# A change to a kernel

A Trainium2 kernel in Tile. Each change is traced through the code before it is run; then its result is given, and at the end why.

## The inputs

From the reference program:

~~~python
D_MODEL = 2048
BATCH = 1
SEQ = 256
DEPTH = 1
LRU_WIDTH = D_MODEL
LRU_HEADS = 16
LRU_HEAD_DIM = LRU_WIDTH // LRU_HEADS
CONV_W = 4
LRU_C = 8.0
HEAD_DIM = 128
N_Q_HEADS = 16
N_KV_HEADS = 4
GQA_GROUP = N_Q_HEADS // N_KV_HEADS
WINDOW = 128
ATTN_WIDTH = N_Q_HEADS * HEAD_DIM
KV_WIDTH = N_KV_HEADS * HEAD_DIM
N_BRANCHES = 2
C_IN = 2 * LRU_WIDTH + ATTN_WIDTH + 2 * KV_WIDTH + N_BRANCHES * D_MODEL
SPLITS = tuple(np.cumsum([LRU_WIDTH, LRU_WIDTH, ATTN_WIDTH, KV_WIDTH, KV_WIDTH]).tolist())
FFN_HIDDEN = int(math.ceil(8 * D_MODEL / 3 / 256) * 256)
N_MOD = 6
EPS = 1e-6
kernel_name = "hybrid_rglru_swa_sink_adaln_block"
_drawn_inputs = setup_inputs
def setup_inputs(seed: int = 0) -> dict:
    key = jax.random.key(seed)
    ks = jax.random.split(key, 24)
    f32 = jnp.float32
    def nrm(k, shape, scale):
        return jax.random.normal(k, shape, f32) * scale
    a0 = jax.random.uniform(ks[11], (DEPTH, LRU_WIDTH), f32, 0.9, 0.999)
    p0 = a0 ** (1.0 / LRU_C)
    lru_lambda = jnp.log(p0) - jnp.log1p(-p0)
    return {
        "x": nrm(ks[0], (BATCH, SEQ, D_MODEL), 1.0),
        "c": nrm(ks[1], (BATCH, D_MODEL), 1.0),
        "ada_w": nrm(ks[2], (DEPTH, D_MODEL, N_MOD * D_MODEL), D_MODEL ** -0.5),
        "ada_b": nrm(ks[3], (DEPTH, N_MOD * D_MODEL), 0.01),
        "norm1_g": 1.0 + nrm(ks[4], (DEPTH, D_MODEL), 0.02),
        "w_in": nrm(ks[5], (DEPTH, D_MODEL, C_IN), D_MODEL ** -0.5),
        "b_in": nrm(ks[6], (DEPTH, C_IN), 0.01),
        "conv_w": nrm(ks[7], (DEPTH, CONV_W, LRU_WIDTH), CONV_W ** -0.5),
        "conv_b": nrm(ks[8], (DEPTH, LRU_WIDTH), 0.01),
        "lru_wa": nrm(ks[9], (DEPTH, LRU_HEADS, LRU_HEAD_DIM, LRU_HEAD_DIM), LRU_HEAD_DIM ** -0.5),
        "lru_ba": nrm(ks[10], (DEPTH, LRU_WIDTH), 0.01),
        "lru_wx": nrm(ks[12], (DEPTH, LRU_HEADS, LRU_HEAD_DIM, LRU_HEAD_DIM), LRU_HEAD_DIM ** -0.5),
        "lru_bx": nrm(ks[13], (DEPTH, LRU_WIDTH), 0.01),
        "lru_lambda": lru_lambda,
        "sinks": nrm(ks[14], (DEPTH, N_Q_HEADS), 0.5),
        "w_lru_out": nrm(ks[15], (DEPTH, LRU_WIDTH, D_MODEL), LRU_WIDTH ** -0.5),
        "w_attn_out": nrm(ks[16], (DEPTH, ATTN_WIDTH, D_MODEL), ATTN_WIDTH ** -0.5),
        "w_o": nrm(ks[17], (DEPTH, D_MODEL, D_MODEL), D_MODEL ** -0.5),
        "norm2_g": 1.0 + nrm(ks[18], (DEPTH, D_MODEL), 0.02),
        "w_ffn_in": nrm(ks[19], (DEPTH, D_MODEL, 2 * FFN_HIDDEN), D_MODEL ** -0.5),
        "w_ffn_out": nrm(ks[20], (DEPTH, FFN_HIDDEN, D_MODEL), FFN_HIDDEN ** -0.5),
        "final_g": 1.0 + nrm(ks[21], (D_MODEL,), 0.02),
    }
def setup_inputs(seed=0):
    import zlib
    import numpy as np
    out = dict(_drawn_inputs(seed))
    spreads = {}
    factors = {'ada_b': 2.782,
     'norm1_g': 4.259,
     'b_in': 4.816,
     'conv_b': 5.821,
     'lru_ba': 40.35,
     'lru_bx': 27.97,
     'sinks': 7.97,
     'norm2_g': 4.583,
     'final_g': 7.701}
    for name, (base, spread) in spreads.items():
        noise = np.random.default_rng([zlib.crc32(name.encode()), seed]).standard_normal(out[name].shape)
        drawn = base * np.exp(spread * noise) if base else spread * noise
        out[name] = __import__('jax').numpy.asarray(drawn.astype(out[name].dtype))
    for name, factor in factors.items():
        out[name] = (out[name] * factor).astype(out[name].dtype)
    return out
~~~

## The kernel

This version passes the check below. Parts that the changes do not touch are left out, as marked.

~~~python
import math
from bisect import bisect_left
from contextlib import ExitStack
import concourse.bass as bass
import concourse.tile as tile
from concourse import mybir
from concourse.masks import make_identity
from concourse._compat import with_exitstack
F32 = mybir.dt.float32
F32R = mybir.dt.float32r
AF = mybir.ActivationFunctionType
ALU = mybir.AluOpType
AX = mybir.AxisListType
PSUM = bass.MemoryType.PSUM
P = 128
D = 2048
S = 256
NK = D // P
HID = 5632
NH = HID // P
EPS = 1e-6
NEG = -1.0e30
QK = 128 ** -0.5
CH = 1024
V_C, V_N1, V_N2 = 0, 16, 32
V_BIN = 48
V_CW = V_BIN + 88
V_CB = V_CW + 64
V_BA, V_BX, V_LAM = V_CB + 16, V_CB + 32, V_CB + 48
V_ADA = V_CB + 64
V_SINK = V_ADA + 96
NV = V_SINK + 16
SL_U, SL_LG, SL_Q, SL_K, SL_V, SL_GL, SL_GA = 0, 4, 8, 12, 13, 14, 18
ADA_T = (0, 1, 2, 3, 4, 5)
AHEAD, N_HI, N_LO, N_ADA, N_B4 = 6, 4, 3, 2, 25
N_H, N_C = 8, 2
N_K = 1
N_WARM = (6, 15, 5)
N_WARM_2 = (2, 5)
N_PIECES, N_F, K_FIRST = 3, 4, 2
H_0 = 2.0
H_US = 0.07
AHEAD_T = 2.5
SLACK = (2.5, 3.0, 4.0, 2.0, 1.5)
HOLD = 4
LATE = 1.0
LOW = 1.0
T_START = (31.0, 33.0)
N_MADE, N_HOLD = 5, 4
T_SUM = (27.0, 18.5)
FETCHES = ((-3, 0, "g2"), (-1, 0, 0), (1, 0, 1)), ((-11, 1, "g2"), (-9, 1, 0), (-7, 1, 1), (-3, 1, "fg"))
SEVEN = tuple(range(2, 36, 4))
SEVEN_1 = (4, 6, 10, 12)
SEVEN_O = (0, 2, 4, 6)
def _order(text):
    order = []
    for word in text.split():
        ks, kind = word[1:].split("."), word[0]
        order += [
            (int(k), n) for k in ks
            for n in {"7": ("u", "v"), "u": ("u",), "v": ("v",), "b": (0, 1), "l": (0,), "r": (1,)}[kind]
        ]
    return order
ORDER_O = _order("b0.8 72.4.6 b10.12.14"), _order("l8.10 70 l12 72.4 l14.6 r8.10.12.14.6")
SLAB_G = 4
ORDER_1 = _order("l0.2 r0.2 b6.8.10.12 74 b14"), _order("b0.2 74.6 b8 710.12 b14")
TURNS = "PP" + "uPvPP" + "uPvuPvP" * 4 + "P" + "PPPPPPPP", "PP" + "uPvPP" + "uPvuPvP" * 4 + "P"
EARLY = NH - 2 * N_HOLD
N_SPARE = 5
T_PE, T_DVE, T_ACT, T_DMA = 2.724 / 1024, 1.13 / 1024, 0.95 / 1024, 1.46 / 1024
@with_exitstack
def hybrid_layer(
    ctx: ExitStack, tc, vecs, x_t, x_r, ada_k, ada_t, w_in, bv_row, bm_row, lru_w, w_lru, w_att, w_o,
    w_f1, w_f2a, w_f2d, w_f2b, w_f2c, fg_row, out,
):
    nc = tc.nc
    ctx.enter_context(tc.manual_schedule())
    const = ctx.enter_context(tc.tile_pool(name="const", bufs=1))
    wp = ctx.enter_context(tc.tile_pool(name="wp", bufs=1))
    bp = ctx.enter_context(tc.tile_pool(name="bp", bufs=N_B4 + N_H + N_ADA + N_C))
    sp = ctx.enter_context(tc.tile_pool(name="sp", bufs=2))
    ps = ctx.enter_context(tc.tile_pool(name="ps", bufs=8, space=PSUM))
    dp = ctx.enter_context(tc.tile_pool(name="dp", bufs=1, space=bass.MemoryType.DRAM))
    used = {"b4": 0, "m": 0}
    room = {"b4": N_B4 - 1, "m": 4}
    def free(b4=0, m=0):
        used["b4"] -= b4
        used["m"] -= m
    def b4(name, dt=F32, shape=(4, S)):
        used["b4"] += 1
        return bp.tile([P, *shape], dt, tag="b4", name=name)
    def h_tiles(name):
        ts = [bp.tile([P, 2, 2, S], F32R, tag="b4", name=f"{name}{i}") for i in range(N_H)]
        return [[ts[kt // 2][:, kt % 2, i, :] for i in range(2)] for kt in range(NK)]
    def sum_bank(name):
        return ps.tile([P, 512], F32, tag="bank", name=name)
    def wtile(name):
        return ps.tile([P, 2, S], F32, tag="bank", name=name)
    def mtile(name):
        used["m"] += 1
        return sum_bank(name)
    def f32(ap):
        return ap.bitcast(F32)
    def rows(t):
        return slice(t * P, (t + 1) * P)
    def early_root():
        nc.scalar.activation(sp.tile([P, 1], F32, tag="st", name="early"), eps_t, AF.Sqrt)
    vec = const.tile([P, NV], F32, name="vec")
    nc.sync.dma_start(vec, vecs)
    def load_x(name):
        ts = []
        for q in range(4):
            t = b4(f"{name}{q}")
            nc.sync.dma_start(t, x_t[:, 4 * q:4 * q + 4, :])
            ts.append(t)
        return ts
# ... lines 117 to 120 left out
    ones = const.tile([P, P], F32, name="ones")
    nc.vector.memset(ones, 1.0)
    eps_t = const.tile([P, 1], F32, name="eps_t")
    nc.vector.memset(eps_t, EPS)
    ident = const.tile([P, P], F32, name="ident")
    make_identity(nc, ident)
    def keep_warm(n, of_w=False):
        warm = in_rows_of(wtile("warm")) if of_w else mtile("warm")
        for _ in range(n):
            nc.tensor.matmul(warm[:, 0:P], lhsT=ones, rhs=ones, start=True, stop=True)
        free(m=0 if of_w else 1)
    keep_warm(N_WARM[0])
    cact = const.tile([P, NK], F32, name="cact")
    nc.scalar.activation(cact, vec[:, V_C:V_C + NK], AF.Silu)
    early_root()
    crow = [bp.tile([P, CH], F32, tag="b4", name=f"crow{j}") for j in range(N_C)]
    def crow_of(i):
        return crow[i // 2][:, i % 2 * 512:(i % 2 + 1) * 512]
# ... lines 139 to 147 left out
    def squares(q):
        for h in ((slice(0, 4),) if q < 3 else (slice(0, 2), slice(2, 4))):
            nc.scalar.activation(sqx[q][:, h, :], xT[q][:, h, :], AF.Square)
        a = sqx[q]
        for n in (2, 1):
            nc.vector.tensor_tensor(a[:, 0:n, :], a[:, 0:n, :], a[:, n:2 * n, :], op=ALU.add)
        if q in (1, 2):
            nc.vector.tensor_tensor(a[:, 0, :], a[:, 0, :], sqx[q - 1][:, 0, :], op=ALU.add)
    def c_rows(a, b):
        for i in range(a, b):
            nc.vector.tensor_copy(crow_of(i), c_ps[i])
            free(m=1)
# ... lines 160 to 168 left out
    def sum_first(a, b):
        for k in range(a, b):
            nc.tensor.matmul(
                sc_ps, lhsT=cact[:, k:k + 1].broadcast_to([P, P]), rhs=first[k // 8][:, k % 8, :],
                start=k == 0, stop=k == NK - 1,
            )
    clock = {"pe": 0.0, "dve": 0.0, "act": 0.0, "dma": 0.0, "more": 0.0, "slack": SLACK[0]}
    def charge(dve=0.0, act=0.0):
        clock["dve"] = max(clock["dve"], clock["pe"]) + dve
        clock["act"] = max(clock["act"], clock["pe"]) + act
    def on_pe(t):
        clock["more"] += t
    def load_time(cols):
        clock["dma"] = max(clock["dma"], clock["pe"]) + cols * T_DMA
        return clock["dma"] + 2
    posts = []
    streams = []
    sides = []
    def run_posts():
        for g in list(posts):
            try:
                charge(*next(g))
            except StopIteration:
                posts.remove(g)
    class Side:
        def __init__(self, gen, most=1):
            self.gen, self.most = gen, most
            self.cost = next(gen)
        def fits(self):
            c = self.cost
            return all(n == 0 or used[k] + n <= room[k] for k, n in zip(("b4", "m"), c[2:4])) and (len(c) < 5 or c[4]())
        def advance(self, force=False):
            if self.cost is None or not (force or self.fits()):
                return False
            charge(*self.cost[:2])
            self.cost = next(self.gen, None)
            return True
        def finish_to(self, there):
            while not there():
                assert self.advance(True)
        def finish(self, meanwhile):
            while self.cost is not None:
                if not self.advance():
                    clock["pe"] += 1
                    meanwhile()
    def run_sides(end):
        for s in sides:
            for _ in range(s.most):
                if s.cost is None:
                    break
                if max(clock["dve"], clock["pe"]) + s.cost[0] > end + clock["slack"]:
                    if s.fits():
                        return
                    break
                if max(clock["act"], clock["pe"]) + s.cost[1] > end + clock["slack"] or not s.advance():
                    break
    class Item:
        def __init__(self, src, cols, mm, post=None, keep=False, weight=1, used=None, before=()):
            self.src, self.cols, self.mm, self.post, self.keep, self.weight = src, cols, mm, post, keep, weight
            self.used, self.before = slice(*(used or (0, cols))), list(before)
            self.sums = None
    items = []
    live = {}
    at = {"fill": 0, "add": 0, "load": 0, "made": 0, "hi": 0, "lo": 0}
    def do_sum(j):
        def do(i):
            if items[i].sums is not None:
                items[i].sums[j]()
                load_time(CH)
        return do
    def do_load(i):
        src, cols = items[i].src, items[i].cols
        if callable(src):
            live[i] = [None, None, None, 0.0]
            return
        raw = wp.tile([P, CH], F32, tag="raw", name=f"raw{i}", bufs=AHEAD - 1)
        cs = items[i].used
        nc.sync.dma_start(raw[:, cs], src)
        live[i] = [raw, None, None, load_time(cs.stop - cs.start)]
    def do_made(i):
        src = items[i].src
        if callable(src):
            clock["dve"] = max(clock["dve"], live[i - 1][3])
            live[i][0], t = src(i)
            charge(t, 0)
            live[i][3] = clock["dve"]
    def do_hi(i):
        cs, keep = items[i].used, items[i].keep
        if keep:
            hi = b4(f"hi{i}", F32R, (CH,))
        else:
            hi = wp.tile([P, CH], F32R, tag="hi", name=f"hi{i}", bufs=N_HI)
        nc.scalar.copy(hi[:, cs], live[i][0][:, cs])
        clock["act"] = max(clock["act"], live[i][3])
        charge(0, (cs.stop - cs.start) * T_ACT)
        live[i][1], live[i][3] = hi, clock["act"]
    def do_lo(i):
        cs, keep = items[i].used, items[i].keep
        if keep:
            lo = b4(f"lo{i}", F32R, (CH,))
        else:
            lo = wp.tile([P, CH], F32R, tag="lo", name=f"lo{i}", bufs=N_LO)
        raw, hi = live[i][0], live[i][1]
        nc.vector.tensor_tensor(lo[:, cs], raw[:, cs], f32(hi[:, cs]), op=ALU.subtract)
        clock["dve"] = max(clock["dve"], live[i][3])
        charge((cs.stop - cs.start) * T_DVE, 0)
        live[i][2], live[i][3] = lo, clock["dve"]
    made = []
    def upto(what, fn, n):
        while at[what] < min(n, len(items)):
            fn(at[what])
            at[what] += 1
    starts = []
    def within(i, t):
        while len(starts) < len(items):
            last = items[len(starts) - 1]
            starts.append(starts[-1] + last.cols * T_PE * last.weight if starts else 0.0)
        return bisect_left(starts, starts[i] + t)
    def step(i):
        it = items[i]
        if not items[min(i + N_LO, len(items)) - 1].keep:
            run_posts()
        upto("load", do_load, i + AHEAD)
        upto("made", do_made, i + N_MADE)
        upto("hi", do_hi, i + N_HI)
        upto("lo", do_lo, i + N_LO)
        while made:
            made.pop()()
        if items[min(i + N_LO, len(items)) - 1].keep:
            run_posts()
        upto("fill", do_sum(0), within(i, T_SUM[0]))
        upto("add", do_sum(1), within(i, T_SUM[1]))
        for stage in it.before:
            charge(*stage())
        for h in streams:
            h.fetch()
        _, hi, lo, t = live.pop(i)
# ... lines 306 to 309 left out
        clock["pe"], clock["more"] = end + clock["more"], 0.0
        if it.post is not None:
            posts.append(it.post())
    def in_rows_of(bank):
        return bank.rearrange("p j n -> p (j n)")
    def mm3s(jobs):
        for ps, (ah, al), (rh, _), start, _ in jobs:
            nc.tensor.matmul(ps, lhsT=ah, rhs=rh, start=start, stop=False, skip_group_check=True)
            nc.tensor.matmul(ps, lhsT=al, rhs=rh, start=False, stop=False, skip_group_check=True)
        for ps, (ah, _), (_, rl), _, stop in jobs:
            nc.tensor.matmul(ps, lhsT=ah, rhs=rl, start=False, stop=stop, skip_group_check=True)
    def add_slab(slab, name, act, k0, k1, post, before=None, late=0):
        banks = []
        def products(a, b):
            def go(hi, lo):
                if a == k0 + late and before is not None:
                    before()
                if a == k0:
                    banks.extend(wtile(f"{name}_{k0}_{i}") for i in range(2))
                jobs = []
                for t in range(2):
                    for kt in range(a, b):
                        acts = [x[:, rows(t)] for x in act(kt)]
                        w = [x[:, (kt - a) * 512:(kt - a + 1) * 512] for x in (hi, lo)]
                        jobs.append((in_rows_of(banks[t]), acts, w, kt == k0, kt == k1 - 1))
                if b < k1:
                    mm3s(jobs)
                    return
                for t in range(2):
                    mm3s(jobs[t * (b - a):(t + 1) * (b - a)])
            return go
        for a in range(k0, k1, 2):
            b = min(a + 2, k1)
            items.append(Item(
                slab[:, a * 512:b * 512], (b - a) * 512, products(a, b), (lambda: post(banks)) if b == k1 else None,
            ))
    SUMS = 4
    FIRST, SECOND = ("p", "00", "01"), (*"qru", "10")
    def seven(loads, block, by_k, act, bank, first_of, last_of, post=None):
        got, quad = {}, []
        where = {(k, n): (k, n * 512) if by_k else (n, k * 512) for k in range(2) for n in range(2)}
        def products(*jobs):
            def go(hi, lo):
                todo = []
                for a, c0, to in jobs:
                    w = [h[:, c0:c0 + 512] for h in (hi, lo)]
                    todo.append((bank(to), act(a), w, first_of(to), last_of(to)))
                mm3s(todo)
            return go
        def fill():
            x = got["x"] = bp.tile([P, CH], F32, tag="b4", name="wx")
            for j in range(2):
                nc.gpsimd.dma_start(x[:, j * 512:(j + 1) * 512], block(0, 1))
        def add():
            for j in range(2):
                nc.gpsimd.dma_start(got["x"][:, j * 512:(j + 1) * 512], block(j, j), accum_op=ALU.add)
        def first(i):
            return got["x"], 0
        def second(i):
            def raw(*kn):
                l, c0 = where[kn]
                return live[quad[l].at][0][:, c0:c0 + 512]
            y = bp.tile([P, CH], F32, tag="b4", name="wy")
            nc.vector.tensor_tensor(y[:, 0:512], got["x"][:, 0:512], raw(1, 1), op=ALU.add)
            r10 = raw(1, 0)
            made.append(lambda: nc.vector.tensor_tensor(y[:, 512:], y[:, 0:512], r10, op=ALU.add))
            return y, 1.2
# ... lines 377 to 388 left out
    def put(half):
        for it in half:
            it.at = len(items)
            items.append(it)
    def sums_of(to, a11, a12, a21, a22):
        s1, s2, s3, s4 = (to[:, i, :] for i in range(SUMS))
        nc.vector.tensor_tensor(s1, a21, a22, op=ALU.subtract)
        nc.vector.tensor_tensor(s3, a11, a21, op=ALU.subtract)
        nc.vector.tensor_tensor(s2, s1, a11, op=ALU.subtract)
        nc.vector.tensor_tensor(s4, a12, s2, op=ALU.add)
    def add_quads(name, slabs, order, parts, sums, folded, ends):
        banks, v, halves_of = {}, [], {}
        touched = [
# ... lines 402 to 404 left out
        def bank(to):
            if to not in banks:
                banks[to] = sum_bank(f"{name}{to}")
            return banks[to]
        def first_of(to):
            new = to not in begun
            begun.add(to)
            return new
        def is_last(i):
            return lambda to: not any(to in t for t in touched[i + 1:])
# ... lines 415 to 429 left out
        def act(k):
            def of_a(a):
                if a > 2:
                    return [sums(k)[:, h, a - 3, :] for h in range(2)]
                return [h[:, rows(a // 2)] for h in parts(k + (a > 0))]
            return of_a
# ... lines 436 to 469 left out
    modc = const.tile([P, 6, NK], F32, name="modc")
    class Halves:
        def __init__(self, srcs):
            self.srcs, self.got, self.n, self.own = srcs, [], 0, 0
            self.spare, self.limit, self.ahead = lambda: False, len(srcs), AHEAD_T
        def fetch(self):
            while self.n < min(len(self.srcs), self.limit) and clock["dma"] < clock["pe"] + self.ahead:
                if self.own < N_ADA:
                    t = bp.tile([P, CH], F32, tag="b4", name=f"aw{self.n}")
# ... lines 479 to 488 left out
        def here(self):
            return bool(self.got) and self.got[0][2] < clock["pe"] + LATE
        def take(self):
            t, kind, _ = self.got.pop(0)
            if kind == "own":
                self.own -= 1
            else:
                free(b4=1)
            return t
# ... lines 498 to 520 left out
    def hact(kt):
        while kt not in h_done:
            if not hmod.advance() and not ada.advance():
                clock["pe"] += 1
                halves.fetch()
        return h[kt]
    normed = set()
    h_done = set()
    def x_norm(kt, n):
        x = xT[kt // 4][:, kt % 4:kt % 4 + n, :]
        nc.vector.tensor_tensor(x, x, rx.unsqueeze(1).broadcast_to([P, n, S]), op=ALU.mult)
        normed.update(range(kt, kt + n))
    hx = {}
    def h_f32(kt):
        tj = hx[kt] = sp.tile([P, S], F32, tag="t2", name=f"hx{kt}")
        nc.scalar.activation(
            tj, xT[kt // 4][:, kt % 4, :], AF.Identity, bias=modc[:, 0, kt:kt + 1], scale=modc[:, 1, kt:kt + 1],
        )
    def h_low(kt):
        nc.vector.tensor_tensor(h[kt][1], hx[kt], f32(h[kt][0]), op=ALU.subtract)
        h_done.add(kt)
# ... lines 542 to 562 left out
        free(b4=4)
        make_mask()
    START = [s + g for g in range(4) for s in (SL_U, SL_LG)] + [SL_K, SL_V] + list(range(SL_Q, SL_Q + 4))
    ready = set()
    acc, ga = {}, {}
    def start_post(i, s, last):
        def post(banks):
            if i == 0:
                acc[s] = b4(f"acc{s}")
            a = acc[s].rearrange("p (t a) n -> p t (a n)", t=2)
            for t in range(2):
                if i > 0 or s == SL_V:
                    nc.vector.tensor_tensor(a[:, t, :], in_rows_of(banks[t]), a[:, t, :] if i else bvb[0], op=ALU.add)
                else:
                    nc.scalar.copy(a[:, t, :], in_rows_of(banks[t]))
            yield (1.4, 0) if i > 0 or s == SL_V else (0, 1.3)
            if i == 0 and s == SL_V:
                free(b4=1)
            if not last:
                return
            if s != SL_V:
                if s not in START[-4:]:
                    yield 0, 0
                for j in range(4):
                    for t in range(2):
                        nc.tensor.transpose(banks[j // 2][:, j % 2, rows(t)], a[:, t, j * P:(j + 1) * P], ident)
                on_pe(0.87)
                for j in range(4):
                    v = V_BIN + 4 * s + j
                    nc.scalar.activation(acc[s][:, j, :], banks[j // 2][:, j % 2, :], AF.Identity, bias=vec[:, v:v + 1])
                yield 0, 1.7
            ready.add(s)
        return post
    def piece_ready(i):
        def before():
            if i == N_PIECES - 1:
                sides[:0] = mix
                halves.spare = lambda: False
                clock["slack"] = SLACK[2]
        return before
    def slower():
        clock["slack"] = SLACK[4]
        return 0, 0
    def faster():
        clock["slack"] = SLACK[2]
        return 0, 0
    bvb = []
    def load_bias():
        bvb.append(b4("bvb", F32, (512,)))
        nc.sync.dma_start(bvb[0], bv_row.partition_broadcast(P))
    class First:
        def __init__(self, slabs):
            self.slabs, self.w, self.banks = slabs, {}, []
        def load(self, kt):
            for n, s in enumerate(self.slabs):
                if n % 2 == 0:
                    t = b4(f"wf{kt}{n}", F32, (2, 512))
                self.w[kt, n] = t[:, n % 2, :]
                nc.sync.dma_start(t[:, n % 2, :], w_in[s][:, kt * 512:(kt + 1) * 512])
        def products(self, kt, n):
# ... lines 623 to 632 left out
            if n % 2:
                free(b4=1)
        def post(self, n):
            for _ in start_post(0, self.slabs[n], False)(self.banks[n]):
                pass
            if n > 1:
                free(m=2)
# ... lines 640 to 654 left out
    for i in range(N_PIECES):
        for n in range(N_F if i == 0 else 0, len(START)):
            s, k0, k1 = START[n], ends[i][n], ends[i + 1][n]
            add_slab(
                w_in[s], f"wi{s}", hact, k0, k1, start_post(i, s, k0 < NK == k1),
                piece_ready(i) if s == START[0] else load_bias if (i, s) == (0, SL_K) else None,
            )
            if (i, n) == (N_PIECES - 1, len(START) - 4):
                items[-1].before.append(slower)
    items[-1].before.append(faster)
    gate_d = {m: dp.tile([NK, P], F32, name=f"gate_d{m}") for m in (2, 5)}
    def ada_to(*ms):
        while not {(m, kt) for m in ms for kt in range(NK)} <= cols_done:
            if not ada.advance():
                clock["pe"] += 1
                halves.fetch()
    def gate_rows(m):
        ada_to(m)
        ps = mtile(f"g{m}_ps")
        nc.tensor.transpose(ps[0:NK, 0:P], modc[:, m, :], ident)
        row = sp.tile([P, S], F32, tag="t2", name=f"g{m}_row")
        nc.scalar.copy(row[0:NK, 0:P], ps[0:NK, 0:P])
        free(m=1)
        nc.gpsimd.dma_start(gate_d[m], row[0:NK, 0:P])
    def gate_half(m, h):
        return gate_d[m][8 * h:8 * h + 8, :].rearrange("k p -> (k p)").partition_broadcast(P)
    nsp = const.tile([P, NK], F32, name="nsp")
    psp = const.tile([P, NK], F32, name="psp")
    def decay(_):
        lam = vec[:, V_LAM:V_LAM + NK]
        e_ = sp.tile([P, NK], F32, tag="sm", name="e_")
        z_ = sp.tile([P, NK], F32, tag="sm2", name="z_")
        w_ = sp.tile([P, NK], F32, tag="sm3", name="w_")
# ... lines 688 to 711 left out
    def lru(g):
# ... lines 713 to 717 left out
        def cw(k, j):
            c = V_CW + 16 * k + 4 * g + j
            return vec[:, c:c + 1]
# ... lines 721 to 734 left out
        waiting = []
        def sigmoids():
            for ps, dst, i, vb in waiting:
                for j in range(2):
                    h = 4 * g + 2 * i + j
                    nc.scalar.activation(dst[:, 2 * i + j, :], ps[:, j, :], AF.Sigmoid, bias=vec[:, vb + h:vb + h + 1])
            waiting.clear()
            free(m=2)
# ... lines 743 to 755 left out
        free(b4=1)
# ... lines 757 to 781 left out
        free(b4=5)
        yield 0, 0
        yield 0, 1
        yh, yl = b4(f"yh{g}", F32R), b4(f"yl{g}", F32R)
        nc.scalar.copy(yh, uc)
        yield 1.13, 0
        nc.vector.tensor_tensor(yl, uc, f32(yh), op=ALU.subtract)
        free(b4=1)
        y_hi[g], y_lo[g] = yh, yl
    masks = []
    def make_mask():
        mask = sp.tile([P, 256], F32, tag="rx", name="mask", bufs=1)
        masks.append(mask)
        nc.vector.memset(mask, 0.0)
        nc.gpsimd.affine_select(
            out=mask[:, 0:P], in_=mask[:, 0:P], compare_op=ALU.is_gt, fill=NEG, base=0,
            pattern=[[1, P]], channel_multiplier=-1,
        )
        nc.gpsimd.affine_select(
            out=mask[:, P:256], in_=mask[:, P:256], compare_op=ALU.is_ge, fill=NEG, base=0,
            pattern=[[-1, P]], channel_multiplier=1,
        )
    at_hi, at_lo = {}, {}
    def attention(g):
        yield 0, 0, 3, 0, lambda: len(y_hi) == 4
        qT, kT = acc[SL_Q + g], acc[SL_K]
        vt = acc[SL_V].rearrange("p (t a) n -> p t (a n)", t=2)
        oh, ol = b4(f"oh{g}", F32R), b4(f"ol{g}", F32R)
        sink = vec[:, V_SINK + 4 * g:V_SINK + 4 * g + 4]
        for blk in range(2):
# ... lines 812 to 835 left out
            mx = sp.tile([P, 4], F32, tag="mx", name=f"mx{g}{blk}")
            nm = sp.tile([P, 4], F32, tag="nm", name=f"nm{g}{blk}")
            den = sp.tile([P, 4], F32, tag="den", name=f"den{g}{blk}")
            es = sp.tile([P, 4], F32, tag="es", name=f"es{g}{blk}")
# ... lines 840 to 842 left out
            nc.vector.tensor_scalar(nm, mx, -1.0, None, op0=ALU.mult)
            nc.vector.tensor_tensor(es, sink, mx, op=ALU.subtract)
            yield 0, 2.0 + 0.5 * blk
            nc.scalar.activation(es, es, AF.Exp)
# ... lines 847 to 863 left out
            for kb in range(blk + 1):
                pT = sp.tile([P, 512], F32, tag="t2", name=f"pT{g}{blk}{kb}")
                nc.scalar.copy(pT, pts[kb])
                pTs.append(pT)
            free(m=blk + 1)
# ... lines 869 to 875 left out
            yield 0, 0.55
            nc.scalar.copy(oh[:, :, dst], pov)
            yield 0.6, 0
            nc.vector.tensor_tensor(ol[:, :, dst], pov, f32(oh[:, :, dst]), op=ALU.subtract)
            free(m=1)
        free(b4=2)
        at_hi[g], at_lo[g] = oh, ol
    def mixers(todo):
        for f, g in todo:
            yield from f(g)
    gl, m_hi, m_lo, m_sum = {}, {}, {}, {}
    bias = {}
    def load_gate_bias(s):
        def before():
            bias[s] = sp.tile([P, 512], F32, tag="bm", name=f"bm{s}", bufs=1)
            nc.sync.dma_start(bias[s], bm_row[(s - SL_GL) * 512:(s - SL_GL + 1) * 512].partition_broadcast(P))
        return before
    def gate_post(s, i, to):
        def post(banks):
            dst, b = b4(f"gate{s}", F32, (2, 512)), bias.pop(s)
            for t in range(2):
                nc.vector.tensor_tensor(dst[:, t, :], in_rows_of(banks[t]), b, op=ALU.add)
            yield 1.4, 0
            nc.scalar.activation(dst, dst, AF.Sigmoid)
            to[i] = dst
            yield 0, 1.1
        return post
    def gated(banks, g):
        for t in range(2):
            nc.vector.tensor_tensor(g[:, t, :], in_rows_of(banks[t]), g[:, t, :], op=ALU.mult)
    def lru_post(s):
        def post(banks):
            clock["slack"] = SLACK[1]
            if s == 3:
                free(b4=8)
                halves.spare = lambda: len(halves.got) - halves.own < N_SPARE and not h2 and (
                    len(at_lo) == 4 or used["b4"] + 4 <= room["b4"]
                )
            gated(banks, gl[s])
            yield 1.4, 0
        return post
    def turned(rows_, name):
        pts = [mtile(f"{name}{i}").rearrange("p (j n) -> p j n", n=S) for i in range(2)]
        for j in range(4):
            for t in range(2):
                nc.tensor.transpose(pts[j // 2][:, j % 2, rows(t)], rows_[:, t, j * P:(j + 1) * P], ident)
        on_pe(0.87)
        return pts
    def parts_of(pts, hi, lo):
        for i in range(2):
            nc.scalar.copy(hi[:, 2 * i:2 * i + 2, :], pts[i])
        yield 0, 1.2
        for i in range(2):
            nc.vector.tensor_tensor(lo[:, 2 * i:2 * i + 2, :], pts[i], f32(hi[:, 2 * i:2 * i + 2, :]), op=ALU.subtract)
        free(m=2)
        yield 1.4, 0
    def att_post(s):
        def post(banks):
            gated(banks, ga[s])
            yield 1.4, 0
            nc.vector.tensor_tensor(ga[s], ga[s], gl[s], op=ALU.add)
            yield 1.13, 0
            yield 0, 0
            pts = turned(ga[s], f"mt{s}")
            yield 0, 0
            mh, ml = b4(f"mh{s}", F32R), b4(f"ml{s}", F32R)
            for i in range(2):
                nc.scalar.copy(mh[:, 2 * i:2 * i + 2, :], pts[i])
            fs = {}
            for j in range(2):
                if 4 * s + 2 * j in SEVEN_O:
                    x = fs[j] = b4(f"ms{s}{j}", F32, (8, P))
                    nc.scalar.copy(x[:, 0:2, :], pts[j][:, :, 0:P])
                    nc.scalar.copy(x[:, 2, :], pts[j][:, 1, P:])
            yield 0, 1.2 + 0.7 * len(fs)
            for i in range(2):
                nc.vector.tensor_tensor(
                    ml[:, 2 * i:2 * i + 2, :], pts[i], f32(mh[:, 2 * i:2 * i + 2, :]), op=ALU.subtract
                )
            yield 1.4, 0
            for j, x in fs.items():
                sums_of(x[:, 3:7, :], x[:, 0, :], x[:, 1, :], pts[j][:, 0, P:], x[:, 2, :])
                yield 0.9, 0
            free(m=2)
            m_hi[s], m_lo[s] = mh, ml
            free(b4=2)
            for j, x in fs.items():
                m = m_sum[4 * s + 2 * j] = b4(f"mp{s}{j}", F32R, (2, SUMS, P))
                nc.scalar.copy(m[:, 0], x[:, 3:7, :])
                yield 0, 0.6
                nc.vector.tensor_tensor(m[:, 1], x[:, 3:7, :], f32(m[:, 0]), op=ALU.subtract)
                free(b4=1)
                yield 0.6, 0
        return post
    def force(g):
        return any([m.advance() for m in mix])
    def of(his, los, until=None):
        def act(kt):
            g = kt // 4
            while until is not None and g not in los:
                assert until(g), (used, [x.cost for x in mix])
            while until is None and g not in los:
                run_posts()
            return his[kt // 4][:, kt % 4, :], los[kt // 4][:, kt % 4, :]
        return act
    for i in range(4):
        add_slab(w_in[SL_GL + i], f"wgl{i}", hact, 0, NK, gate_post(SL_GL + i, i, gl), load_gate_bias(SL_GL + i), 4)
    yact = of(y_hi, y_lo, lambda g: force(g))
    aact = of(at_hi, at_lo, lambda g: force(g))
    for s in range(4):
        add_slab(w_lru[s], f"wl{s}", yact, 0, NK, lru_post(s))
    for i in range(4):
        add_slab(w_in[SL_GA + i], f"wga{i}", hact, 0, NK, gate_post(SL_GA + i, i, ga), load_gate_bias(SL_GA + i), 4)
    g1 = []
    def first_gate():
        gate_rows(2)
        for h in range(2):
            g1.append(b4(f"g1{h}", F32, (CH,)))
            nc.gpsimd.dma_start(g1[h], gate_half(2, h))
    for s in range(4):
        add_slab(w_att[s], f"wa{s}", aact, 0, NK, att_post(s), first_gate if s == 3 else None)
    x1d = dp.tile([S, D], F32, name="x1d")
    xr, x1T, pts = [], {}, {}
    ss2 = const.tile([P, 2, 4], F32, name="ss2")
    def load_rows(s):
        def before():
            xr.append(b4(f"xr{s}", F32, (2, 512)))
            nc.sync.dma_start(xr[s], x_r[:, s * 512:(s + 1) * 512].rearrange("(t p) n -> p t n", p=P))
            if s == 3:
                ada_to(3, 4)
            return 0, 0
        return before
    def keep_rows(s):
        nc.sync.dma_start(x1d[:, s * 512:(s + 1) * 512].rearrange("(t p) n -> p t n", p=P), xr[s])
    def g1_of(s):
        return g1[s // 2][:, s % 2 * 512:(s % 2 + 1) * 512]
    def o_post(s):
        def post(banks, v):
            if s == 3:
                second_norm([banks["01"], banks["11"]])
                return
            clock["slack"] = SLACK[3]
            if s == 2:
                early_root()
            y = b4(f"yo{s}", F32, (2, 512))
            own = [banks[f"{t}{s % 2}"] for t in range(2)]
            if s == 2:
                for t in range(2):
                    nc.vector.tensor_tensor(v[0][:, t, :], own[t], v[0][:, t, :], op=ALU.add)
                yield 1.2, 0
                nc.vector.tensor_tensor(y, v[0], over_rows(s), op=ALU.mult)
                yield 1.13, 0
                free(b4=1)
            else:
                for t in range(2):
                    nc.vector.tensor_tensor(y[:, t, :], own[t], g1_of(s), op=ALU.mult)
                yield 1.2, 0
                yield 0, 0
            nc.vector.tensor_tensor(xr[s], xr[s], y, op=ALU.add)
            yield 1.13, 0
            if s < 2:
                yield 0, 0
                yield 0, 0
            for t in range(2):
                nc.scalar.activation(y[:, t, :], xr[s][:, t, :], AF.Square, accum_out=ss2[:, t, s:s + 1])
            assert s == 2 or f"fold{s}" in ready
            keep_rows(s)
            free(b4=1)
            yield 0, 1.6
        return post
    def over_rows(s):
        return g1_of(s).unsqueeze(1).broadcast_to([P, 2, 512])
    def folded(*slabs):
        def fold(v):
            for s in slabs:
                x = v[s % 2]
                nc.vector.tensor_tensor(x, x, over_rows(s), op=ALU.mult)
                yield 1.13, 0
                nc.vector.tensor_tensor(xr[s], xr[s], x, op=ALU.add)
                ready.add(f"fold{s}")
                free(b4=1)
                yield 1.13, 0
        return fold
    mact = of(m_hi, m_lo)
    def msum(k):
        while k not in m_sum:
            run_posts()
        return m_sum[k]
    for i, fold in enumerate((folded(0, 1), folded(3))):
        start = len(items)
        last = [[k for k, n in ORDER_O[i] if n == j][-1] for j in range(2)]
        add_quads(
            f"wo{i}", [w_o[2 * i], w_o[2 * i + 1]], ORDER_O[i], mact, msum, fold,
            {(last[j], j): o_post(2 * i + j) for j in range(2)},
        )
        for j in range(2):
            items[start + 2 + j].before.append(load_rows(2 * i + j))
    def hold_sides():
        clock["slack"] = -1e9
        return 0, 0
    items[-HOLD].before.append(hold_sides)
    def turn(p, of_w=False):
        pt = wtile(f"pt{p}") if of_w else mtile(f"pt{p}").rearrange("p (j n) -> p j n", n=S)
        for j in range(2):
            for t in range(2):
                c = (2 * p + j) % 4 * P
                nc.tensor.transpose(pt[:, j, rows(t)], xr[p // 2][:, t, c:c + P], ident)
        pts[p] = (pt, 0 if of_w else 1)
    def turned_copy(p, eng):
        pt, m = pts.pop(p)
        x1T[p] = b4(f"x1T{p}", F32, (2, S))
        eng(x1T[p], pt)
        free(m=m)
    h2, h_sum = {}, {}
    def second_norm(banks):
# ... lines 1091 to 1096 left out
        for t in range(2):
# ... lines 1098 to 1100 left out
            if t == 0:
                turned_copy(0, nc.scalar.copy)
        keep_rows(3)
        turn(4, True)
        sr = sp.tile([P, 2], F32, tag="rc", name="sr")
# ... lines 1106 to 1111 left out
        r2, diag = b4("r2")[:, 0, :], y[:, 0, 0:S]
        nc.vector.tensor_scalar(diag[:, rows(0)], ident, sr[:, 0:1], None, op0=ALU.mult)
        nc.scalar.activation(diag[:, rows(1)], ident, AF.Copy, scale=sr[:, 1:2])
        r2_ps = wtile("r2_ps")[:, 0, :]
        keep_warm(N_WARM_2[0], True)
        nc.tensor.matmul(r2_ps, lhsT=ones, rhs=diag, start=True, stop=True)
        keep_warm(N_WARM_2[1], True)
        def scaled(p, r):
            if p in pts:
                (pt, m), x1T[p] = pts.pop(p), b4(f"x1T{p}", F32, (2, S))
            else:
                pt, m = x1T[p], 0
            for j in range(2):
                nc.vector.scalar_tensor_tensor(
                    x1T[p][:, j, :], pt[:, j, :], modc[:, 4, 2 * p + j:2 * p + j + 1], r, op0=ALU.mult, op1=ALU.mult
                )
            free(m=m)
        def high(p):
            for j in range(2):
                kt = 2 * p + j
                nc.scalar.activation(hh[kt][0], x1T[p][:, j, :], AF.Identity, bias=modc[:, 3, kt:kt + 1])
        def low(p):
            for j in range(2):
                kt = 2 * p + j
                nc.vector.scalar_tensor_tensor(
                    hh[kt][1], x1T[p][:, j, :], modc[:, 3, kt:kt + 1], f32(hh[kt][0]),
                    op0=ALU.add, op1=ALU.subtract,
                )
        lows = set()
        def rest():
            turn(7)
            for p in range(NK // 2):
                if p + 2 < NK // 2:
                    low(p + 2)
                    lows.add(p + 2)
                if p + 3 < NK // 2:
                    scaled(p + 3, r2)
                    high(p + 3)
                yield 1.33, 1.4
        def token_sums():
            for k in SEVEN_1:
                while k // 2 not in lows:
                    yield 0, 0
                x = x1T[k // 2]
# ... lines 1156 to 1158 left out
                hs = sp.tile([P, 512], F32, tag="t2", name=f"hs{k}").rearrange("p (i n) -> p i n", n=P)
                sums_of(hs, x[:, 0, rows(0)], x[:, 1, rows(0)], x[:, 0, rows(1)], x[:, 1, rows(1)])
                h_sum[k] = b4(f"hs{k}", F32R, (2, SUMS, P))
                nc.scalar.copy(h_sum[k][:, 0], hs)
                yield 1.0, 0.6
                nc.vector.tensor_tensor(h_sum[k][:, 1], hs, f32(h_sum[k][:, 0]), op=ALU.subtract)
                yield 0.6, 0
        scaled(0, r2_ps)
        high(0)
        nc.scalar.copy(r2, r2_ps)
        low(0)
        scaled(1, r2)
# ... lines 1171 to 1175 left out
        charge(3.5, 1.6)
        posts.extend((rest(), token_sums()))
    f_hi, f_lo, f_sum = {}, {}, {}
    def h2act(kt):
        return h2["parts"][kt]
    def f_parts(s, pts):
# ... lines 1182 to 1188 left out
        if plain_:
            fc = b4(f"fc{s}", F32R, (2, 2, S))
            nc.scalar.copy(fc[:, 0], pts[plain_[0]])
        for j in seven_:
            fs = f_sum[4 * s + 2 * j] = b4(f"fs{s}{j}", F32, (8, P))
            nc.scalar.copy(fs[:, 0:2, :], pts[j][:, :, 0:P])
            nc.scalar.copy(fs[:, 2, :], pts[j][:, 1, P:])
        yield 0, 1.3
        if plain_:
            nc.vector.tensor_tensor(fc[:, 1], pts[plain_[0]], f32(fc[:, 0]), op=ALU.subtract)
            f_hi[s], f_lo[s] = fc[:, 0], fc[:, 1]
        for j in seven_:
            fs = f_sum[4 * s + 2 * j]
            sums_of(fs[:, 3:7, :], fs[:, 0, :], fs[:, 1, :], pts[j][:, 0, P:], fs[:, 2, :])
        free(m=2)
        yield 1.5, 0
    def add_pair(s):
        order = ORDER_1[min(s, 1)]
        def gated_rows(banks, v):
# ... lines 1208 to 1220 left out
            yield from f_parts(s, pts)
        start = len(items)
        add_quads(f"f{s}", [w_f1[s], w_f1[11 + s]], order, h2act, lambda k: h_sum[k], None, {(14, 1): gated_rows})
        if s == SLAB_G:
            items[start + 2].before.append(all_modulations)
    def all_modulations():
        gate_rows(5)
        return 0, 0
    for s in range(11):
# ... lines 1230 to 1232 left out
    def last_first():
        fin["ss"] = const.tile([P, 2, 5], F32, name="ss3")
    def x2_of(t, a, b):
        return fin["x2", t, a // CH][:, a % CH:(b - 1) % CH + 1]
    def g2_of(a, b):
        return fin["g2", a // CH][:, a % CH:(b - 1) % CH + 1]
    def fg_of(a, b):
        return fin["fg", a // CH][:, a % CH:(b - 1) % CH + 1]
    def bank(t, n):
        if (t, n) not in fin:
            fin[t, n] = sum_bank(f"pf{t}{n}")
        return fin[t, n]
    def fetch(h, *what):
        def stage():
            cs = slice(h * CH, (h + 1) * CH)
            for t in what:
                if t == "fg":
                    x = fin["fg", h] = bp.tile([P, CH], F32, tag="b4", name=f"fg{h}")
                    nc.sync.dma_start(x, fg_row[cs].partition_broadcast(P))
                elif t == "g2":
                    x = fin["g2", h] = bp.tile([P, CH], F32, tag="b4", name=f"g2{h}")
                    nc.sync.dma_start(x, gate_half(5, h))
                else:
                    x = fin["x2", t, h] = bp.tile([P, CH], F32, tag="b4", name=f"x2{t}{h}")
                    nc.sync.dma_start(x, x1d[rows(t), cs])
            return 0, 0
        return stage
    def out_products(jobs, t2=(0, 1), hold=None, after=None):
        def go(hi, lo):
            if hold is not None:
# ... lines 1263 to 1265 left out
            mm3s([
                (
                    bank(t, n), [x[:, rows(t)] for x in fact(kt)], [w[:, c0:c0 + 512] for w in (hi, lo)],
                    kt == 0, kt == (EARLY - 2 if (t, n) == (1, 3) else NH) - 1,
                )
# ... lines 1271 to 1277 left out
        def parts_high():
            hi = parts[0] = b4(f"ah{n}_{k}", F32R, (8, P))
            nc.scalar.copy(hi[:, 0:7, :], f_sum[k][:, 0:7, :])
            return 0, 0.9
        def parts_low():
            lo = parts[1] = b4(f"al{n}_{k}", F32R, (8, P))
            nc.vector.tensor_tensor(lo[:, 0:7, :], f_sum[k][:, 0:7, :], f32(parts[0][:, 0:7, :]), op=ALU.subtract)
            return 1.0, 0
        def own(to):
            if to not in "pqru":
                return bank(int(to[0]), n + int(to[1]))
            if k == SEVEN[0]:
                fin[to] = sum_bank(f"p{to}{n}")
            return fin[to]
# ... lines 1292 to 1299 left out
    def combined(n):
# ... lines 1301 to 1303 left out
        def add(t, j, x):
            y = sp.tile([P, 512], F32, tag="t2", name=f"yv{n}{t}{j}")
            x2 = x2_of(t, (n + j) * 512, (n + j + 1) * 512)
            nc.vector.tensor_tensor(y, x, g2_of((n + j) * 512, (n + j + 1) * 512), op=ALU.mult)
            nc.vector.tensor_tensor(x2, y, x2, op=ALU.add)
# ... lines 1309 to 1321 left out
        free(b4=2)
# ... lines 1323 to 1325 left out
    def add_block(t, ps, c0, cols, dst=None):
        x2 = x2_of(t, c0, c0 + cols)
        y = sp.tile([P, 512], F32, tag="t2", name=f"y{t}_{c0}")[:, :cols]
        nc.vector.tensor_tensor(y, ps, g2_of(c0, c0 + cols), op=ALU.mult)
        dst = x2 if dst is None else dst
        nc.vector.tensor_tensor(dst, y, x2, op=ALU.add)
        return y, dst
    def residual(t, n):
        y, x2 = add_block(t, fin[t, n], n * 512, 512)
        yield
        nc.scalar.activation(y, x2, AF.Square, accum_out=fin["ss"][:, t, n:n + 1])
    def blocks(n0, n1):
        def post():
            last = None
            for n in range(n0, n1):
                for t in range(2):
                    g = residual(t, n)
                    next(g)
                    if last is not None:
                        next(last, None)
                    last = g
                    yield 1.2, 0.7
            next(last, None)
            for t in range(2):
                for _ in range((18, 6)[t] * (n1 - n0 - 1)):
                    yield 0, 0
                x2 = x2_of(t, n0 * 512, n1 * 512)
                nc.vector.tensor_tensor(x2, x2, fg_of(n0 * 512, n1 * 512), op=ALU.mult)
                yield 0.6 * (n1 - n0), 0.7 * (1 - t)
# ... lines 1355 to 1378 left out
    held = []
    def root(t, ss, bias):
        r = sp.tile([P, 1], F32, tag="r3", name=f"r3{t}")
        nc.scalar.activation(r, ss, AF.Sqrt, bias=bias, scale=1.0 / D)
        return r
    def finish_first():
        for _ in residual(0, 3):
            pass
        st = sp.tile([P, 1], F32, tag="st", name="st30")
# ... lines 1388 to 1396 left out
    def early_rows():
        add_block(1, fin[1, 3], 3 * 512, 512)
        early_root()
        yield 1.2, 0
    def last_rows():
        for i in range(2):
            ps = fin["late", i] = wtile(f"late{i}")[:, 0, :]
            for n, (hi, lo, (kt, _, c0)) in enumerate(held):
                mm3s([(
                    ps, [a[:, rows(1)] for a in fact(kt)], [w[:, c0 + i * 256:c0 + (i + 1) * 256] for w in (hi, lo)],
                    n == 0, n == len(held) - 1,
                )])
    def finish_last():
# ... lines 1410 to 1416 left out
        pre = sp.tile([P, 1], F32, tag="st", name="st31")
# ... lines 1418 to 1448 left out
    def fetch_to(n):
        halves.spare, halves.limit, halves.ahead = lambda: halves.n < n, n, 1e9
        halves.fetch()
# ... lines 1452 to 1463 left out
    rc = sp.tile([P, 2], F32, tag="rc", name="rc")
    nc.scalar.activation(rc, ssc[:, 0:2], AF.Sqrt, bias=eps_t, scale=1.0 / D)
    free(m=1)
    sum_first(NK // 2, NK)
    def until(cols):
        while not cols <= cols_done:
            ada.advance(True)
# ... lines 1471 to 1479 left out
    rx = sp.tile([P, S], F32, tag="rx", name="rx", bufs=1)
# ... lines 1481 to 1491 left out
    hx[0] = sp.tile([P, S], F32, tag="t2", name="hx0")
    nc.vector.tensor_scalar(hx[0], x0, modc[:, 0, 0:1], None, op0=ALU.add)
    normed.update((0, 1))
    free(b4=6, m=1)
# ... lines 1496 to 1536 left out
    def slabs(w):
        n = w.shape[1] // 512
        return w.reshape(NK, P, n, 512).transpose(2, 1, 0, 3).reshape(n, P, NK * 512)
    def pairs(w):
        return w.reshape(-1, 2, P, 512).transpose(0, 2, 1, 3).reshape(-1, P, CH)
# ... lines 1542 to 1564 left out
def kernel(**inputs):
# ... lines 1566 to 1569 left out
    for name, a in _layout(inputs).items():
        arrays[f"in_{name}_dram"] = a
        args.append(
            nc.dram_tensor(f"in_{name}_dram", a.shape, mybir.dt.from_np(a.dtype), kind="ExternalInput").ap()
        )
    args.append(nc.dram_tensor("out_dram", (S, D), F32, kind="ExternalOutput").ap())
# ... lines 1576 to 1580 left out
~~~

## The check

Each version is built for the chip and then run in the instruction-level simulator with its race detector on. The run must end, and the outputs must be finite and agree with the reference within bounds. A version can fail by a data race, a semaphore race, a deadlock, NaN or inf, wrong values, a read of memory that it has not written, or a refusal by the build. The simulator fills memory that was never written with NaN and refuses most reads of bytes that still belong to an earlier tile. Tile gives a tile its slot at its first write; tiles of one tag take their slots in the order in which the code first writes them, while other ready work may be reordered; a deadlock over slots is found when the kernel is built.

## Change 1, to the kernel above

~~~diff
--- before.py
+++ after.py
@@ -51,7 +51,8 @@
 FETCHES = ((-3, 0, "g2"), (-1, 0, 0), (1, 0, 1)), ((-11, 1, "g2"), (-9, 1, 0), (-7, 1, 1), (-3, 1, "fg"))
 SEVEN = tuple(range(2, 36, 4))
 SEVEN_1 = (4, 6, 10, 12)
-SEVEN_O = (0, 2, 4, 6)
+SEVEN_O = (8, 10, 12)
+SEVEN_A = (2, 6, 10)
 def _order(text):
     order = []
     for word in text.split():
@@ -61,7 +62,8 @@
             for n in {"7": ("u", "v"), "u": ("u",), "v": ("v",), "b": (0, 1), "l": (0,), "r": (1,)}[kind]
         ]
     return order
-ORDER_O = _order("b0.8 72.4.6 b10.12.14"), _order("l8.10 70 l12 72.4 l14.6 r8.10.12.14.6")
+ORDER_A = _order("b0.4 72 l8 76 l12 710 r8 l14 r12.14"), _order("b0.4.8 u2 l12 v2 76.10 r12 l14 r14")
+ORDER_O = _order("b0.2.4.6 78.10.12 b14"), _order("l0.2 78 l4 710.12 l14.6 r0.2.4.14.6")
 SLAB_G = 4
 ORDER_1 = _order("l0.2 r0.2 b6.8.10.12 74 b14"), _order("b0.2 74.6 b8 710.12 b14")
 TURNS = "PP" + "uPvPP" + "uPvuPvP" * 4 + "P" + "PPPPPPPP", "PP" + "uPvPP" + "uPvuPvP" * 4 + "P"
@@ -930,9 +932,13 @@
         free(m=2)
         yield 1.4, 0
     def att_post(s):
-        def post(banks):
-            gated(banks, ga[s])
-            yield 1.4, 0
+        def post(banks, v):
+            x = v[s % 2]
+            for t in range(2):
+                nc.vector.tensor_tensor(x[:, t, :], banks[f"{t}{s % 2}"], x[:, t, :], op=ALU.add)
+            nc.vector.tensor_tensor(ga[s], x, ga[s], op=ALU.mult)
+            free(b4=1)
+            yield 2.4, 0
             nc.vector.tensor_tensor(ga[s], ga[s], gl[s], op=ALU.add)
             yield 1.13, 0
             yield 0, 0
@@ -958,7 +964,7 @@
                 yield 0.9, 0
             free(m=2)
             m_hi[s], m_lo[s] = mh, ml
-            free(b4=2)
+            free(b4=2 + (len(SEVEN_A) if s == 3 else 0))
             for j, x in fs.items():
                 m = m_sum[4 * s + 2 * j] = b4(f"mp{s}{j}", F32R, (2, SUMS, P))
                 nc.scalar.copy(m[:, 0], x[:, 3:7, :])
@@ -988,12 +994,44 @@
         add_slab(w_in[SL_GA + i], f"wga{i}", hact, 0, NK, gate_post(SL_GA + i, i, ga), load_gate_bias(SL_GA + i), 4)
     g1 = []
     def first_gate():
-        gate_rows(2)
         for h in range(2):
             g1.append(b4(f"g1{h}", F32, (CH,)))
             nc.gpsimd.dma_start(g1[h], gate_half(2, h))
-    for s in range(4):
-        add_slab(w_att[s], f"wa{s}", aact, 0, NK, att_post(s), first_gate if s == 3 else None)
+        return 0, 0
+    at_sum = {}
+    def att_sums():
+        for k in SEVEN_A:
+            g, j = k // 4, k % 4
+            while g not in at_lo:
+                yield 0, 0
+            a = sp.tile([P, 512], F32, tag="t2", name=f"aa{k}").rearrange("p (i n) -> p i n", n=S)
+            hs = sp.tile([P, 512], F32, tag="t2", name=f"as{k}").rearrange("p (i n) -> p i n", n=P)
+            nc.vector.tensor_tensor(a, f32(at_hi[g][:, j:j + 2, :]), f32(at_lo[g][:, j:j + 2, :]), op=ALU.add)
+            yield 0.6, 0
+            sums_of(hs, a[:, 0, rows(0)], a[:, 1, rows(0)], a[:, 0, rows(1)], a[:, 1, rows(1)])
+            yield 1.0, 0
+            m = b4(f"ap{k}", F32R, (2, SUMS, P))
+            nc.scalar.copy(m[:, 0], hs)
+            yield 0, 0.6
+            nc.vector.tensor_tensor(m[:, 1], hs, f32(m[:, 0]), op=ALU.subtract)
+            at_sum[k] = m
+            yield 0.6, 0
+    def asum(k):
+        while k not in at_sum:
+            run_posts()
+        return at_sum[k]
+    def begin_sums():
+        gate_rows(2)
+        posts.append(att_sums())
+        return 0, 0
+    items[-3].before.append(begin_sums)
+    for i in range(2):
+        start = len(items)
+        add_quads(
+            f"wa{i}", [w_att[2 * i], w_att[2 * i + 1]], ORDER_A[i], aact, asum, None,
+            {(14, j): att_post(2 * i + j) for j in range(2)},
+        )
+    items[start + 12].before.append(first_gate)
     x1d = dp.tile([S, D], F32, name="x1d")
     xr, x1T, pts = [], {}, {}
     ss2 = const.tile([P, 2, 4], F32, name="ss2")
~~~

### Trace

1. Hunks in order.
   - Constants: `SEVEN_O` becomes (8, 10, 12), and `SEVEN_A` (2, 6, 10) is new.
   - `ORDER_A` is new and both `ORDER_O` strings change.
   - `att_post` takes `(banks, v)`. It adds the PSUM banks `f"{t}{s % 2}"` into `v[s % 2]`, multiplies into `ga[s]`, and frees one b4.
   - The last `att_post` also frees 3 b4.
   - `first_gate` loses `gate_rows(2)` and becomes a `before` stage.
   - `att_sums` is new. It uses two `t2` tiles per k and one b4 tile `ap{k}`.
   - `asum` and `begin_sums` are new. The four `w_att` slabs become two `add_quads`, with `begin_sums` at `items[-3]` of the last gate slab and `first_gate` at `items[start + 12]`.

2. Does every k pair of each half appear exactly once?
   - `ORDER_A[0]`: b0, b4, 72, l8, 76, l12, 710, r8, l14, r12, r14. Left plain is 0, 4, 8, 12, 14, right plain is the same, and the sevens are 2, 6, 10.
   - `ORDER_A[1]`: b0.4.8, u2, l12, v2, 76, 710, r12, l14, r14 covers the same set.
   - `ORDER_O[0]`: b0.2.4.6, 78.10.12, b14. `ORDER_O[1]`: left 0, 2, 4, 14, 6, right 0, 2, 4, 14, 6, and the sevens 8, 10, 12.
   - All are complete and match `SEVEN_A` and `SEVEN_O`. The end keys (14, 0) and (14, 1) are the last plain item of each side.

3. Is the seven-product algebra usable on `w_att` without sign changes? `fill` and `add` give B01+B00 and B01+B11. `second` gives B00+B01+B11, then all four. `sums_of` has s1 = a21-a22, s2 = s1-a11, s3 = a11-a21, s4 = a12+s2. This is the Winograd form with B01 and B10 negated and the sign moved into the second A column and second C column, so the stored weights need no negation. `add_quads` and `_layout` are partly left out. The printed `slabs` helper gives [P, NK*512] rows, which `add_slab` sliced as `a * 512`.

4. Are the operands of `att_sums` right?
   - k = 2 gives g = 0, j = 2; k = 6 gives g = 1, j = 2; k = 10 gives g = 2, j = 2. `at_hi[g][:, 2:4, :]` is [P, 2, 256], and `a` is 512 viewed as (2, 256).
   - `hs` is (4, 128), and `m[:, 0]` is [P, 4, 128], read as `sums(k)[:, h, a - 3, :]`.
   - hi+lo in fp32 restores the value. The arguments follow `token_sums`: token 0 for both k, then token 1 for both k. Everything here is in SBUF.

5. Can `asum` spin for ever? It only calls `run_posts()`, and `att_sums` waits on `while g not in at_lo`, which the sides fill.
   - Products of seven 2 follow b0, whose `aact` forces g = 0.
   - Seven 6 follows b4, which forces g = 1.
   - Seven 10 follows l8, which forces g = 2.
   - The second quad group finds all of them. The post was queued before the first item. The loop ends.

6. Does `t2` (two slots) suffer from `a` and `hs` living across yields? If attention emitted pT0 and pT1 between the write of `a` and its read, pT1 on ScalarE would have to wait until the first matmul into `po` has read pT0. That needs attention unfinished three items before the attention slabs. Attention may start once `len(y_hi) == 4`, which `yact` forces in the first lru slab, and 29 items of lru slabs plus 29 of gate slabs, about 160 us, follow. Printed yields of one block total a few microseconds, so four groups should end long before. The interleaving is not excluded by an assertion, so a residual risk stays.

7. PSUM: quads hold 00, 01, 10, 11, p, q, r, u, all eight banks.
   - Take l14 of group 0 as step 0. `att_post(0)` does its first stage at +1, calls `turned` at +4, and has no `fs`, so it frees at +7.
   - `att_post(1)` is appended at +2, turns at +6, and frees at +9.
   - Group 1 runs b0, b4, b8 at +3 to +8 with four banks, and p comes at about +9 after `run_posts`. Four plus four is eight.
   - After group 1, `att_post(2)` has two `fs` and frees at about +9. `att_post(3)` is appended one step after s = 2, has one, and frees at about +9.
   - `ORDER_O[0]` now has eight plain items, reaching +9, before 78. The reordering fits.
   - `gate_rows(2)` takes its bank before any quad opens.

8. Is `v[s % 2]` there when `att_post` starts? In group 0 the last seven is followed by r8 and then l14, so the post's first stage is two items later, as in `710.12 l14.6` with `o_post(2)` reading `v[0]`. For s = 3 it is r12, l14, r14: later still. The lines that append to `v` are left out. The distance equals that of the old `72.4 l14.6`, whose consumer also read `v[0]` at once.

9. The assert `f"fold{s}" in ready` now has only b14 after the last seven, where six plain items stood. Call the last seven's item X.
   - `o_post(0)` starts at X+2 and asserts on its sixth advance, X+7.
   - `o_post(1)` asserts at X+8. `fold0` is ready two advances after the combination and `fold1` four.
   - With a combination of c advances, ready is X+c+2 and X+c+4, so c of at most 4 suffices.
   - `o_post(2)` needs `v[0]` at X+3, so c should be about 3. It closes, though the combination's lines are left out.

10. Each new VectorE add in `att_post` reads one PSUM bank and one SBUF tile: `banks[...]` and `x[:, t, :]`, both 512 wide. The final multiply is SBUF only.

11. First read of `g1`: `first_gate` issues at item 12 of about 22 in group 1. `gate_d[2]` is written in `gate_rows(2)` well before, and Tile orders the DRAM tile. `ada_to(2)` now runs about 27 items earlier; m = 2 follows 0 and 1 in `ADA_T`, and the loop forces progress by fetching. `ada`'s bounds are left out.

12. b4 slots: 25+8+2+2 = 37.
   - Late in the last gate slab: at 8, gates 7, spares 5, h 8, own 2, crow 2, wx 2, about 34.
   - In group 0: at 8, `ap` 3, gates 8, `v` 2, mh and ml 2, spares 5, own 2, crow 2, wx and wy 4, about 36.
   - After group 1 the at and `ap` tiles have had their last reads at r14 before `fs` tiles come.

   No count passes 37, as an estimate.

13. u2, l12, v2: y is made with the u part at most four items back. `live.pop(i)` comes after `made` within a step, and of the six items loaded two are callables, so five `raw` slots keep the needed one.

14. Weighing: no printed line fails. The riskiest new access is `att_post`'s read of `v[s % 2]`, closed by the same two-item distance that `o_post(2)` has. The remaining risks are slot order in `t2` and b4, and the fold assertion. A pass is expected.

Verdict before the run: it passes the check (chance of passing: 69 in 100).

### Result

The version passed the check.

## Why change 1 passed

A near version deadlocked:

~~~text
DeadlockException: Deadlock detected!
Tile g2_ps_6349 (needed by I-6350, InstMatmult from kernel.py::676) is waiting for a slot of tag 'bank' of pool 'ps' (bufs=8); all of that tag's slots are held by wa100_6106, wa101_6139, wa110_6107, wa111_6140, wa1p_6271, wa1q_6326, wa1r_6309, wa1u_6310.
Tile lo251_6363 (needed by I-6364, InstTensorTensor from kernel.py::274) is waiting for a slot of tag 'lo' of pool 'wp' (bufs=3); all of that tag's slots are held by lo248_6323, lo249_6337, lo250_6347.
[cut]
~~~

From that version to this one:

~~~diff
--- before.py
+++ after.py
@@ -995,5 +995,4 @@
     g1 = []
     def first_gate():
-        gate_rows(2)
         for h in range(2):
             g1.append(b4(f"g1{h}", F32, (CH,)))
@@ -1023,4 +1022,5 @@
         return at_sum[k]
     def begin_sums():
+        gate_rows(2)
         posts.append(att_sums())
         return 0, 0
~~~

The place most easily broken is the PSUM bank for `gate_rows(2)`. It takes one through `mtile` for `g2_ps`, from tag `bank` with eight slots.

One `wa1` quad group opens eight sum banks: 00, 01, 10, 11, p, q, r, u. The near version called `gate_rows(2)` inside `first_gate`, hooked by `items[start + 12].before`. Counting four items for each seven, that is inside the second seven of the second group. Its message lists exactly those eight `wa1` banks as holders while `g2_ps_6349` waits.

They are released only after later products of the same group. The kernel writes the transpose (I-6350) ahead of those products and `tc.manual_schedule()` keeps that order, so neither can advance. The full `lo` tag (`lo248`, `lo249`, `lo250`) is likely the consequence: their readers are matmuls behind the stalled transpose.

In the passing version `begin_sums` calls `gate_rows(2)` at `items[-3].before`, three items before the last `wga` slab ends and before any `wa0` or `wa1` bank exists. `first_gate` keeps only the tiles `g1` and their DMAs out of `gate_d`, which need no bank. Before this change the call sat among `add_slab` slabs, which open two banks each.

The deciding rule comes from the code (`bufs=8`, one bank per name) and the message. The deadlock was found at build, so nothing reached a chip.

The trace in hindsight. The forecast was right. Step 7 decided it: all eight banks are named, and "`gate_rows(2)` takes its bank before any quad opens" is the line that the near run confirms. Step 14 nevertheless ranked `v[s % 2]` as the riskiest access and did not weigh the bank.

Step 6 is false in "29 items of lru slabs": `yact` first needs g = 3 at kt = 12, the seventh item of the first slab, so 25 of 32 items follow. With 29 gate items that is 54 items, about 147 us, not "about 160 us". The conclusion stands.

Steps 3, 8, 9, 12 and 13 leaned on left-out lines or estimates. For this build and run the pass settles the fold assertion, the `t2` order and the b4 count.

To carry over. When slabs with two sum banks become quad groups that fill all eight PSUM slots, find every helper called among their items that takes a bank of the same tag, and check that it runs while a slot is free or can be freed by earlier work.
